# Residual tail and output stage spread over four engines, PE warm-up matmuls, and the head/normalisation order in the mixer

A Trainium2 kernel in raw Bass, reviewed for correctness before it was run.

## The reference

~~~python
import jax, jax.numpy as jnp
from jax import lax
import numpy as np
D_MODEL = 1024
BATCH = 1
SEQ = 512
DEPTH = 2
D_MIX = D_MODEL
D_RNN = D_MIX // 2
RNN_HEADS = 8
RNN_BLOCK = D_RNN // RNN_HEADS
CONV_WIDTH = 4
CONV_PAD = (2, 1)
LRU_C = 8.0
GLA_HEADS = 4
GLA_DV_TOTAL = D_MIX - D_RNN
GLA_DK_TOTAL = GLA_DV_TOTAL // 2
GLA_DV = GLA_DV_TOTAL // GLA_HEADS
GLA_DK = GLA_DK_TOTAL // GLA_HEADS
GLA_RANK = 16
GLA_TAU = 16.0
GLA_CHUNK = 64
D_FF = ((8 * D_MODEL + 2) // 3 + 255) // 256 * 256
D_IN = 2 * D_RNN + 2 * GLA_DK_TOTAL + 2 * GLA_DV_TOTAL + 2 * GLA_RANK
RMS_EPS = 1e-6
kernel_name = 'hymba_rglru_gla_encoder'
def rms_norm(x, gain):
    xf = x.astype(jnp.float32)
    y = xf * lax.rsqrt(jnp.mean(xf * xf, axis=-1, keepdims=True) + RMS_EPS)
    return (y * gain.astype(jnp.float32)).astype(x.dtype)
def centred_depthwise_conv(x, w, b):
    y = lax.conv_general_dilated(
        x, w[:, None, :], window_strides=(1,), padding=[CONV_PAD],
        dimension_numbers=('NWC', 'WIO', 'NWC'), feature_group_count=x.shape[-1])
    return y + b
def linear_scan(a, u, reverse):
    def combine(c1, c2):
        a1, b1 = c1
        a2, b2 = c2
        return a1 * a2, a2 * b1 + b2
    _, h = lax.associative_scan(combine, (a, u), axis=1, reverse=reverse)
    return h
def rg_lru(x, w_a, b_a, w_x, b_x, lam, reverse):
    B, S, _ = x.shape
    xf = x.astype(jnp.float32)
    xh = xf.reshape(B, S, RNN_HEADS, RNN_BLOCK)
    r = jax.nn.sigmoid(jnp.einsum('bshi,hij->bshj', xh, w_a.astype(jnp.float32)).reshape(B, S, D_RNN) + b_a)
    i = jax.nn.sigmoid(jnp.einsum('bshi,hij->bshj', xh, w_x.astype(jnp.float32)).reshape(B, S, D_RNN) + b_x)
    log_a = -LRU_C * r * jax.nn.softplus(-lam.astype(jnp.float32))
    a = jnp.exp(log_a)
    u = xf * i * jnp.sqrt(-jnp.expm1(2.0 * log_a))
    return linear_scan(a, u, reverse)
def gla_chunked(q, k, v, log_a):
    B, S, H, DK = q.shape
    DV = v.shape[-1]
    N = S // GLA_CHUNK
    q = q.astype(jnp.float32).reshape(B, N, GLA_CHUNK, H, DK)
    k = k.astype(jnp.float32).reshape(B, N, GLA_CHUNK, H, DK)
    v = v.astype(jnp.float32).reshape(B, N, GLA_CHUNK, H, DV)
    b = jnp.cumsum(log_a.astype(jnp.float32).reshape(B, N, GLA_CHUNK, H, DK), axis=2)
    b_last = b[:, :, -1]
    q_e = q * jnp.exp(b)
    k_e = k * jnp.exp(-b)
    scores = jnp.einsum('bnihd,bnjhd->bnhij', q_e, k_e)
    mask = jnp.tril(jnp.ones((GLA_CHUNK, GLA_CHUNK), dtype=bool))
    scores = jnp.where(mask, scores, 0.0)
    o_intra = jnp.einsum('bnhij,bnjhv->bnihv', scores, v)
    k_dec = k * jnp.exp(b_last[:, :, None] - b)
    u = jnp.einsum('bnjhd,bnjhv->bnhdv', k_dec, v)
    decay = jnp.exp(b_last)
    def step(state, inp):
        d, u_n = inp
        return d[..., None] * state + u_n, state
    _, s_prev = lax.scan(step, jnp.zeros((B, H, DK, DV), jnp.float32),
                         (jnp.moveaxis(decay, 1, 0), jnp.moveaxis(u, 1, 0)))
    s_prev = jnp.moveaxis(s_prev, 0, 1)
    o_inter = jnp.einsum('bnihd,bnhdv->bnihv', q_e, s_prev)
    return (o_intra + o_inter).reshape(B, S, H, DV)
def hybrid_mixer(h, w_in, conv_w, conv_b, lru_w_a, lru_b_a, lru_w_x, lru_b_x, lru_lambda,
                 rnn_out_norm, gla_w_gate, gla_b_gate, gla_out_norm, w_out):
    B, S, _ = h.shape
    proj = jnp.einsum('bsd,de->bse', h, w_in)
    p1 = D_RNN
    p2 = p1 + D_RNN
    p3 = p2 + GLA_DK_TOTAL
    p4 = p3 + GLA_DK_TOTAL
    p5 = p4 + GLA_DV_TOTAL
    p6 = p5 + GLA_DV_TOTAL
    p7 = p6 + GLA_RANK
    x_r, gate_r, q, k, v, g, lr_f, lr_b = jnp.split(proj, [p1, p2, p3, p4, p5, p6, p7], axis=-1)
    xc = centred_depthwise_conv(x_r, conv_w, conv_b)
    h_f = rg_lru(xc, lru_w_a[0], lru_b_a[0], lru_w_x[0], lru_b_x[0], lru_lambda[0], False)
    h_b = rg_lru(xc, lru_w_a[1], lru_b_a[1], lru_w_x[1], lru_b_x[1], lru_lambda[1], True)
    y_rnn = (h_f + h_b) * jax.nn.gelu(gate_r.astype(jnp.float32))
    y_rnn = rms_norm(y_rnn, rnn_out_norm).astype(h.dtype)
    qh = q.reshape(B, S, GLA_HEADS, GLA_DK) * (GLA_DK ** -0.5)
    kh = k.reshape(B, S, GLA_HEADS, GLA_DK)
    vh = v.reshape(B, S, GLA_HEADS, GLA_DV)
    la_f = jax.nn.log_sigmoid((jnp.einsum('bsr,re->bse', lr_f, gla_w_gate[0]) + gla_b_gate[0]).astype(jnp.float32)) / GLA_TAU
    la_b = jax.nn.log_sigmoid((jnp.einsum('bsr,re->bse', lr_b, gla_w_gate[1]) + gla_b_gate[1]).astype(jnp.float32)) / GLA_TAU
    la_f = la_f.reshape(B, S, GLA_HEADS, GLA_DK)
    la_b = la_b.reshape(B, S, GLA_HEADS, GLA_DK)
    o_f = gla_chunked(qh, kh, vh, la_f)
    o_b = jnp.flip(gla_chunked(jnp.flip(qh, 1), jnp.flip(kh, 1), jnp.flip(vh, 1), jnp.flip(la_b, 1)), 1)
    o = rms_norm(o_f + o_b, gla_out_norm)
    o = o * jax.nn.silu(g.astype(jnp.float32).reshape(B, S, GLA_HEADS, GLA_DV))
    y_gla = o.reshape(B, S, GLA_DV_TOTAL).astype(h.dtype)
    y = jnp.concatenate([y_rnn, y_gla], axis=-1)
    return jnp.einsum('bse,ed->bsd', y, w_out)
def swiglu(h, w_gate, w_up, w_down):
    a = jnp.einsum('bsd,df->bsf', h, w_gate)
    u = jnp.einsum('bsd,df->bsf', h, w_up)
    return jnp.einsum('bsf,fd->bsd', jax.nn.silu(a) * u, w_down)
def setup_inputs(seed: int = 0) -> dict:
    key = jax.random.key(seed)
    ks = jax.random.split(key, 24)
    L = DEPTH
    def nrm(k, shape, scale):
        return jax.random.normal(k, shape, jnp.float32) * scale
    def gain(k, shape):
        return 1.0 + nrm(k, shape, 0.02)
    u = jax.random.uniform(ks[10], (L, 2, D_RNN), jnp.float32, minval=0.9, maxval=0.999)
    a = u ** (1.0 / LRU_C)
    lam = jnp.log(a) - jnp.log1p(-a)
    return {
        'x': nrm(ks[0], (BATCH, SEQ, D_MODEL), 1.0),
        'mix_norm_pre': gain(ks[1], (L, D_MODEL)),
        'mix_norm_post': gain(ks[2], (L, D_MODEL)),
        'w_in': nrm(ks[3], (L, D_MODEL, D_IN), D_MODEL ** -0.5),
        'conv_w': nrm(ks[4], (L, CONV_WIDTH, D_RNN), CONV_WIDTH ** -0.5),
        'conv_b': nrm(ks[5], (L, D_RNN), 0.01),
        'lru_w_a': nrm(ks[6], (L, 2, RNN_HEADS, RNN_BLOCK, RNN_BLOCK), RNN_BLOCK ** -0.5),
        'lru_b_a': nrm(ks[7], (L, 2, D_RNN), 0.01),
        'lru_w_x': nrm(ks[8], (L, 2, RNN_HEADS, RNN_BLOCK, RNN_BLOCK), RNN_BLOCK ** -0.5),
        'lru_b_x': nrm(ks[9], (L, 2, D_RNN), 0.01),
        'lru_lambda': lam,
        'rnn_out_norm': gain(ks[11], (L, D_RNN)),
        'gla_w_gate': nrm(ks[12], (L, 2, GLA_RANK, GLA_DK_TOTAL), GLA_RANK ** -0.5),
        'gla_b_gate': nrm(ks[13], (L, 2, GLA_DK_TOTAL), 0.1),
        'gla_out_norm': gain(ks[14], (L, GLA_DV)),
        'w_out': nrm(ks[15], (L, D_MIX, D_MODEL), D_MIX ** -0.5),
        'ffn_norm_pre': gain(ks[16], (L, D_MODEL)),
        'ffn_norm_post': gain(ks[17], (L, D_MODEL)),
        'w_ffn_gate': nrm(ks[18], (L, D_MODEL, D_FF), D_MODEL ** -0.5),
        'w_ffn_up': nrm(ks[19], (L, D_MODEL, D_FF), D_MODEL ** -0.5),
        'w_ffn_down': nrm(ks[20], (L, D_FF, D_MODEL), D_FF ** -0.5),
    }
def reference(x, mix_norm_pre, mix_norm_post, w_in, conv_w, conv_b, lru_w_a, lru_b_a,
              lru_w_x, lru_b_x, lru_lambda, rnn_out_norm, gla_w_gate, gla_b_gate,
              gla_out_norm, w_out, ffn_norm_pre, ffn_norm_post, w_ffn_gate, w_ffn_up,
              w_ffn_down):
    for l in range(DEPTH):
        h = rms_norm(x, mix_norm_pre[l])
        m = hybrid_mixer(h, w_in[l], conv_w[l], conv_b[l], lru_w_a[l], lru_b_a[l],
                         lru_w_x[l], lru_b_x[l], lru_lambda[l], rnn_out_norm[l],
                         gla_w_gate[l], gla_b_gate[l], gla_out_norm[l], w_out[l])
        x = x + rms_norm(m, mix_norm_post[l])
        h = rms_norm(x, ffn_norm_pre[l])
        f = swiglu(h, w_ffn_gate[l], w_ffn_up[l], w_ffn_down[l])
        x = x + rms_norm(f, ffn_norm_post[l])
    return x
_drawn_inputs = setup_inputs
def setup_inputs(seed=0):
    import zlib
    import numpy as np
    out = dict(_drawn_inputs(seed))
    spreads = {}
    factors = {'lru_b_a': 28.504,
     'lru_b_x': 8.0,
     'rnn_out_norm': 8.666,
     'gla_out_norm': 14.314,
     'ffn_norm_post': 3.333}
    for name, (base, spread) in spreads.items():
        noise = np.random.default_rng([zlib.crc32(name.encode()), seed]).standard_normal(out[name].shape)
        drawn = base * np.exp(spread * noise) if base else spread * noise
        out[name] = __import__('jax').numpy.asarray(drawn.astype(out[name].dtype))
    for name, factor in factors.items():
        out[name] = (out[name] * factor).astype(out[name].dtype)
    return out
~~~

## The kernel before

This version passed the check below.

Parts that the change does not touch are left out, as marked.

~~~python
from contextlib import ExitStack
import concourse.bass as bass
from concourse import mybir
ALU = mybir.AluOpType
ACT = mybir.ActivationFunctionType
F32 = mybir.dt.float32
F32R = mybir.dt.float32r
U8 = mybir.dt.uint8
BF16 = mybir.dt.bfloat16
P = 128
EPS = 1e-6
LRU_C = 8.0
TAU = 16.0
CHUNK = 64
EXP_LN = "natural_log_exp_and_others"
SILU = "silu_and_others"
class Signal:
    def __init__(self, sem, per_layer, before=0):
        self.sem, self.per_layer, self.before = sem, per_layer, before
    def after(self, layer, n):
        return layer * self.per_layer + (n + self.before)
def trunk(nc, x, mix_norm_pre, mix_norm_post, w_in, conv_w, conv_b, lru_w_a, lru_b_a, lru_w_x,
          lru_b_x, lru_lambda, rnn_out_norm, gla_w_gate, gla_b_gate, gla_out_norm, w_out,
          ffn_norm_pre, ffn_norm_post, w_ffn_gate, w_ffn_up, w_ffn_down, out):
    LAYERS, D, D_IN = w_in.shape
    SEQ = x.shape[1]
    D_FF = w_ffn_gate.shape[2]
    D_RNN = conv_w.shape[2]
    RANK, DK_ALL = gla_w_gate.shape[2:]
    DV = gla_out_norm.shape[1]
    HEADS = (D - D_RNN) // DV
    DK = DK_ALL // HEADS
    assert (x.shape[0], SEQ, D, D_RNN, DK, DV, RANK) == (1, 512, 1024, 512, 64, 128, 16)
    NC = D // P
    NS = SEQ // P
    NR = D_RNN // P
    NF = D_FF // P
    PAIRS = HEADS // 2
    NDP = 2 * PAIRS
    NCH = SEQ // CHUNK
    q0 = 2 * D_RNN
    v0 = q0 + 2 * DK_ALL
    g0 = v0 + HEADS * DV
    XR, LR, QK, V, G, GR = 0, NR, NR + 1, NR + 5, NR + 9, NR + 13
    IN_COLS = [c * P for c in range(NR)] + [D_IN - P] + [q0 + c * P for c in range(4)] \
        + [v0 + c * P for c in range(HEADS)] + [g0 + c * P for c in range(HEADS)] \
        + [D_RNN + c * P for c in range(NR)]
    B_OUT = len(IN_COLS)
    B_FF = B_OUT + NC
    B_DOWN = B_FF + 2 * NF
    DOWN_UNITS = [8, 8, NF - 16]
    NB = B_DOWN + 3 * NC
    RAW, SPL = 2, 4
    GAP = SPL - 1
# ... lines 55 to 59 left out
    LOADS = [sum(slot(a, RAW) == s for a in range(NB)) for s in range(RAW)]
# ... lines 61 to 69 left out
    COL_TANH = n_rows
    COL_EXP = n_rows + 2 * NR
    n_cols = n_rows + 4 * NR
    ctx = ExitStack()
    with ctx:
        def sb(name, shape, dt=F32, stack=ctx):
            return stack.enter_context(nc.sbuf_tensor(name, shape, dt))
        def sem(name):
            return ctx.enter_context(nc.semaphore(name))
# ... lines 79 to 132 left out
        bank = [ctx.enter_context(nc.psum_tensor(f"bank{i}", [P, SEQ], F32)) for i in range(8)]
        X_BANKS = [4, 5]
        FIRST = [0, 1, 2, 3]
        IN_BANKS = FIRST + [4, 5] + (B_OUT - 6) * [0, 1]
        LRU_BANKS = [2, 3, 4, 5]
        T_BANKS = [6, 2, 3, 4]
        U_BANKS = [[2, 3], [4, 5]]
        S_BANKS = [[0, 1], [2, 3]]
        O_BANKS = [6, 4, 5, 0]
        OUT_BANKS = [2, 3]
        DOWN_BANKS = [4, 5]
        STAT = 7
        loaded = [Signal(sem(f"loaded{s}"), 16 * LOADS[s]) for s in range(RAW)]
        hi_made = signal("hi_made", NB)
        lo_made = signal("lo_made", NB, RAW)
        block_used = signal("block_used", NB, SPL)
        s_gain, s_par, s_out = sem("s_gain"), sem("s_par"), sem("s_out")
        s_x = [sem(f"s_x{n}") for n in range(NC // 2)]
        lru_loaded, gla_loaded = signal("lru_loaded", 4 * 16), signal("gla_loaded", 2 * 16)
        const_made, masks_made = sem("const_made"), sem("masks_made")
        gain_turned, par_turned, pcol_made, gain_made, sp_step, sp_exp = (
            sem(n) for n in ("gain_turned", "par_turned", "pcol_made", "gain_made", "sp_step", "sp_exp"))
        x_turned, y_turned, y_rows = sem("x_turned"), sem("y_turned"), sem("y_rows")
        par_made, lru_zeroed, scores_zeroed = signal("par_made", 2), signal("lru_zeroed", 2), signal("scores_zeroed", 1)
        x_made = signal("x_made", 2 * NC, NC)
        SQ_RNN, SQ_HEAD, SQ_POST, SQ_POST1, N_SQ = 0, 4, 8, 16, 24
        sq_made = signal("sq_made", N_SQ)
        xsq_made, xacc_made = signal("xsq_made", 2 * NC, NC), signal("xacc_made", 2 * (NC - 1), NC - 1)
        ST_HEAD, ST_POST, ST_PRE1, ST_POST1, N_ST = 2, 6, 8, 9, 11
        stat_mm = signal("stat_mm", N_ST)
        stat_read, rstd_made = signal("stat_read", 9, 1), signal("rstd_made", 9)
        H_Y, H_X1, H_X2 = 0, NC, 2 * NC
# ... lines 165 to 194 left out
        def _(sp_eng):
            def load_block(l, b, s, src, units=8):
                gap = free_after(b, RAW) if isinstance(b, int) else b + (1 - RAW)
                sp_eng.wait_ge(lo_made.sem, lo_made.after(l, gap))
                sp_eng.dma_start(raw[:, s, 0:units * P].rearrange("p (k c) -> p k c", k=units),
                                 src).then_inc(loaded[s].sem, 16)
# ... lines 201 to 223 left out
            with sp_eng.Fori(0, LAYERS) as l:
                for b in range(RAW, QK + 2):
                    load_block(l, b, slot(b, RAW), cols(w_in, l, IN_COLS[b]))
                sp_eng.wait_ge(lru_zeroed.sem, lru_zeroed.after(l, 2))
                for g, w in enumerate((lru_w_a, lru_w_x)):
                    for odd in range(2):
# ... lines 230 to 245 left out
                    k = 0
                    for j, units in enumerate(DOWN_UNITS):
                        b = B_DOWN + 3 * c + j
                        load_block(l, b, slot(b, RAW), w_ffn_down[l, k * P:(k + units) * P, bass.ds(c * P, P)]
                                   .rearrange("(k p) c -> p k c", p=P), units)
                        k += units
                with sp_eng.If(l < LAYERS - 1):
                    first_blocks(l + 1, nc.s_assert_within(
                        l + 1, 1, LAYERS - 1, skip_runtime_bounds_check_because="the last layer is left out"))
            for n in range(2 * NS):
                half, t = divmod(n, NS)
                sp_eng.wait_ge(y_rows, n + 1)
                sp_eng.dma_start(out[0, t * P:(t + 1) * P, half * 512:(half + 1) * 512],
                                 xs[:, t, half * 512:(half + 1) * 512]).then_inc(s_out, 16)
            sp_eng.wait_ge(s_out, 16 * 2 * NS)
        @block.gpsimd
        def _(pool):
            pool.memset(started[:], 0.0).then_inc(lo_made.sem, RAW)
            pool.memset(ones[:], 1.0).then_inc(const_made, 1)
            pool.memset(ident[:], 0.0).then_inc(const_made, 1)
            pool.memset(pre_gain[:, LAYERS, :], 0.0).then_inc(const_made, 1)
            pool.memset(reset[:], 1.0).then_inc(const_made, 1)
            pool.memset(mask32, 1.0).then_inc(const_made, 1)
# ... lines 269 to 286 left out
            def sum_squares(l, n_sq, n_acc):
                for c in range(1, NC):
# ... lines 289 to 291 left out
                    pool.tensor_tensor(y32[:, 0, :], sq[:, 0, :] if c == 1 else y32[:, 0, :], sq[:, c % 2, :],
                                       ALU.add).then_inc(xacc_made.sem, 1)
            def first_blocks(l):
                for b in range(SPL):
# ... lines 296 to 298 left out
            with pool.Fori(0, LAYERS) as l:
# ... lines 300 to 311 left out
                for c in range(1, NR):
                    pool.wait_ge(sq_made.sem, sq_made.after(l, SQ_RNN + c + 1))
                    if c > 1:
                        pool.wait_ge(yacc_made.sem, yacc_made.after(l, c - 1))
                    pool.tensor_tensor(y32[:, 0, :], sq[:, 0, :] if c == 1 else y32[:, 0, :], sq[:, c % 2, :],
                                       ALU.add).then_inc(yacc_made.sem, 1)
                for b in range(B_OUT + 2, B_OUT + NC + SPL):
                    rest_of(l, b)
                sum_squares(l, 0, 0)
                with pool.Fori(1, NF // 2) as i:
                    for j in range(4):
                        b = i * 4 + (B_FF + j)
                        rest(l, b, b + (1 - SPL), j)
                for b in range(B_DOWN, NB):
                    rest_of(l, b, DOWN_UNITS[(b - B_DOWN) % 3])
                with pool.If(l < LAYERS - 1):
                    first_blocks(l + 1)
                    sum_squares(l, NC, NC - 1)
        @block.scalar
        def _(act):
            def head(l, b, s, n_loads, gap, units=8):
                ring = loaded[s % RAW]
                act.wait_ge(ring.sem, ring.after(l, n_loads * 16 + 16))
                act.wait_ge(block_used.sem, block_used.after(l, gap))
                act.activation(w_hi[:, s, 0:units * P], raw[:, s % RAW, 0:units * P],
                               ACT.Copy).then_inc(hi_made.sem, 1)
            def head_of(l, b, units=8):
                head(l, b, slot(b, SPL), loads_before(b), free_after(b, SPL), units)
            def inverse_rms(l, n, mms, features, dst=rstd):
                act.wait_ge(stat_mm.sem, stat_mm.after(l, mms))
                act.activation(dst[:], bank[STAT][:], ACT.Ln, bias=EPS, scale=1.0 / features) \
                    .then_inc(stat_read.sem, 1)
                act.wait_ge(stat_read.sem, stat_read.after(l, n + 1))
                act.activation(dst[:], dst[:], ACT.Exp, scale=-0.5).then_inc(rstd_made.sem, 1)
            def split_x(l, c, n_x, gain):
                act.wait_ge(x_made.sem, x_made.after(l, n_x + c + 1))
                act.activation(h_hi[:, c, :], xT[:, c, :], ACT.Copy, scale=gain).then_inc(y_hi.sem, 1)
            def square_x(l, c, n_acc):
                if c >= 2:
                    act.wait_ge(xacc_made.sem, xacc_made.after(l, n_acc + max(1, c - 2)))
                act.activation(sq[:, c % 2, :], xT[:, c, :], ACT.Square).then_inc(xsq_made.sem, 1)
            def split_and_square_x(l, n_x, n_acc, gain):
                for c in range(NC):
                    split_x(l, c, n_x, gain(c))
                    square_x(l, c, n_acc)
            def split_hi(l, c, n):
                act.wait_ge(y32_made.sem, y32_made.after(l, n + 1))
                act.activation(h_hi[:, c, :], y32[:, c % 2, :], ACT.Copy).then_inc(y_hi.sem, 1)
            def square_of_output(l, c, n_m, n_acc):
                act.wait_ge(m_made.sem, m_made.after(l, n_m + c + 1))
                if c >= 2:
                    act.wait_ge(acc_made.sem, acc_made.after(l, n_acc + c - 1))
                act.activation(sq[:, c % 2, :], m[:, c, :], ACT.Square).then_inc(sq_made.sem, 1)
            def square_of_last(l, psum, n_acc):
                act.wait_ge(block_used.sem, block_used.after(l, NB if n_acc else B_FF))
                act.wait_ge(acc_made.sem, acc_made.after(l, n_acc + NC - 2))
                act.activation(sq[:, (NC - 1) % 2, :], bank[psum][:], ACT.Square) \
# ... lines 369 to 372 left out
            for n, signalled in enumerate((stat_read, z_abs, z_exp, z_log)):
                act.activation(begun[:, n:n + 1], ones[:, 0:1], ACT.Copy).then_inc(signalled.sem, 1)
            for b in range(RAW):
                head_of(0, b)
# ... lines 377 to 387 left out
            with act.Fori(0, LAYERS) as l:
# ... lines 389 to 440 left out
                act.activation(sg, sg, ACT.Silu).then_inc(sgate_made.sem, 1)
                act.wait_ge(in_made.sem, in_made.after(l, B_OUT))
                act.activation(gate_r, gate_r, ACT.Gelu_apprx_tanh).then_inc(gelu_made.sem, 1)
                head_of(l, B_OUT)
                head_of(l, B_OUT + 1)
                act.preload_act_table_set(EXP_LN)
                act.wait_ge(yrnn_made.sem, yrnn_made.after(l, 1))
                for c in range(NR):
                    if c >= 2:
                        act.wait_ge(yacc_made.sem, yacc_made.after(l, max(1, c - 2)))
                    act.activation(sq[:, c % 2, :], y_rnn[:, c, :], ACT.Square).then_inc(sq_made.sem, 1)
                inverse_rms(l, 1, ST_HEAD, D_RNN)
                head_of(l, B_OUT + 2)
                head_of(l, B_OUT + 3)
                for c in range(NR):
                    split_hi(l, c, H_Y + c)
                for h in range(HEADS):
                    act.wait_ge(o_mm.sem, o_mm.after(l, h + 1))
                    act.activation(sq[:, h % 2, :], bank[O_BANKS[h]][:], ACT.Square).then_inc(sq_made.sem, 1)
                    if h:
                        split_hi(l, NR + h - 1, NR + h - 1)
                    if h:
                        act.wait_ge(head_scaled.sem, head_scaled.after(l, h))
                    else:
                        act.wait_ge(y32_made.sem, y32_made.after(l, NR))
                    inverse_rms(l, 2 + h, ST_HEAD + h + 1, DV)
                split_hi(l, NC - 1, NC - 1)
                for c in range(NC):
                    head_of(l, B_OUT + c + SPL)
                    square_of_output(l, c, 0, 0) if c < NC - 1 else square_of_last(l, OUT_BANKS[c % 2], 0)
# ... lines 471 to 495 left out
                with act.If(l < LAYERS - 1):
                    head_of(l + 1, 1)
                    head_of(l + 1, 2)
                square_of_last(l, DOWN_BANKS[(NC - 1) % 2], NC - 1)
                with act.If(l < LAYERS - 1):
                    head_of(l + 1, 3)
                inverse_rms(l, 8, N_ST, D)
                with act.If(l < LAYERS - 1):
                    split_and_square_x(l, NC, NC - 1, lambda c: next_gain[:, c:c + 1])
        @block.tensor
        def _(pe):
            def passes(psum, s, unit, a_hi, a_lo, first, last):
                hi, lo = (w[:, s, unit * P:(unit + 1) * P] for w in (w_hi, w_lo))
                pe.matmul(psum, hi, a_hi, start=first, stop=False)
                pe.matmul(psum, hi, a_lo, start=False, stop=False)
                return pe.matmul(psum, lo, a_hi, start=False, stop=last)
            def project(l, b, s, psum, n_h=None):
                pe.wait_ge(lo_made.sem, lo_made.after(l, b + 1))
                if n_h is not None:
                    pe.wait_ge(y_lo.sem, y_lo.after(l, n_h))
                for k in range(NC):
                    last = passes(bank[psum][:], s, k, h_hi[:, k, :], h_lo[:, k, :], k == 0, k == NC - 1)
                last.then_inc(block_used.sem, 1)
            def project_first(l, b, n_h, n_acc, n_read):
                early = NC - 2
                for k in range(early):
                    pe.wait_ge(y_lo.sem, y_lo.after(l, n_h + k + 1))
                    for n in range(SPL):
                        if k == 0:
                            pe.wait_ge(lo_made.sem, lo_made.after(l, b + n + 1))
                        passes(bank[FIRST[n]][:], n, k, h_hi[:, k, :], h_lo[:, k, :], k == 0, False)
                stat(l, n_read, y32[:, 0, :], xacc_made.sem, xacc_made.after(l, n_acc), True, True)
                pe.wait_ge(y_lo.sem, y_lo.after(l, n_h + NC))
                for n in range(SPL):
                    for k in range(early, NC):
                        last = passes(bank[FIRST[n]][:], n, k, h_hi[:, k, :], h_lo[:, k, :], False, k == NC - 1)
                    last.then_inc(block_used.sem, 1)
            def stat(l, n_read, src, wait_sem, wait_value, first, last):
                if first:
                    pe.wait_ge(stat_read.sem, stat_read.after(l, n_read))
                pe.wait_ge(wait_sem, wait_value)
                pe.matmul(bank[STAT][:], ones[:], src, start=first, stop=last).then_inc(stat_mm.sem, 1)
            def turn4(dst, srcs, size=P):
                for i, src in enumerate(srcs):
                    last = pe.transpose(dst[:, i * P:(i + 1) * P], src, ident[:])
                return last
            pe.wait_ge(const_made, 1)
            pe.matmul(bank[6][:, 0:P], ones[:], ones[:], start=True, stop=True).then_inc(block_used.sem, SPL)
            pe.matmul(bank[6][:, 0:P], ones[:], ones[:], start=True, stop=True).then_inc(z_mm.sem, z_mm.before)
            pe.wait_ge(const_made, 6)
            pe.wait_ge(s_gain, 16)
# ... lines 547 to 549 left out
            for c in range(NC):
                pe.wait_ge(s_x[c // 2], 16)
                if c >= 2:
                    pe.wait_ge(x_made.sem, c - 1)
                for t in range(NS):
                    last = pe.transpose(bank[X_BANKS[c % 2]][:, t * P:(t + 1) * P], xs[:, t, c * P:(c + 1) * P], ident[:])
                last.then_inc(x_turned, 1)
            pe.wait_ge(s_par, 16 * 11)
            for l in range(LAYERS):
                last = pe.transpose(bank[6][:, l * P:l * P + n_rows], prow[:, l, :], ident[0:n_rows, 0:n_rows])
            last.then_inc(par_turned, 1)
            with pe.Fori(0, LAYERS) as l:
# ... lines 562 to 570 left out
                for c in range(NR):
                    pe.wait_ge(conv_step.sem, conv_step.after(l, 4 * (c + 1)))
                    for d in range(2):
                        for g in range(2):
                            if c:
                                pe.wait_ge(lru_sig.sem, lru_sig.after(l, 4 * (c - 1) + 2 * d + g + 1))
                            pe.matmul(bank[LRU_BANKS[2 * d + g]][:], lru_w[:, g, d, c, :], xc[:, c, :],
                                      start=True, stop=True).then_inc(lru_mm.sem, 1)
                pe.wait_ge(gla_loaded.sem, gla_loaded.after(l, 32))
                for k in range(NDP):
# ... lines 581 to 615 left out
                def score(h):
# ... lines 617 to 619 left out
                    for d in range(2):
# ... lines 621 to 623 left out
                        last.then_inc(score_mm.sem, 1)
                def output(h):
                    pair, odd = divmod(h, 2)
                    dst = bank[O_BANKS[h]]
# ... lines 628 to 640 left out
                    last.then_inc(o_mm.sem, 1)
                def head_stat(h):
                    stat(l, 2 + h, sq[:, h % 2, :], sq_made.sem, sq_made.after(l, SQ_HEAD + h + 1), True, True)
                def project_out(b, ks):
                    for k in ks:
                        pe.wait_ge(y_lo.sem, y_lo.after(l, H_Y + k + 1))
                        last = passes(bank[OUT_BANKS[(b - B_OUT) % 2]][:], slot(b, SPL), k, h_hi[:, k, :], h_lo[:, k, :],
                                      k == 0, k == NC - 1)
                    if k == NC - 1:
                        last.then_inc(block_used.sem, 1)
                pe.wait_ge(v_made.sem, v_made.after(l, NS))
                for k in range(NDP - 1):
                    turn_k_dec(k)
# ... lines 654 to 659 left out
                project_in(GR + 3)
                chunk_products(2)
                pe.wait_ge(in_made.sem, in_made.after(l, B_OUT))
                score(0)
                chunk_products(3)
                pe.wait_ge(state_made.sem, state_made.after(l, 3 * (NCH - 1)))
                score(1)
                output(0)
                score(2)
                stat(l, 1, y32[:, 0, :], yacc_made.sem, yacc_made.after(l, NR - 1), True, True)
                pe.wait_ge(state_made.sem, state_made.after(l, state_made.per_layer))
                output(1)
                head_stat(0)
                score(3)
                output(2)
                head_stat(1)
                output(3)
                head_stat(2)
                pe.wait_ge(lo_made.sem, lo_made.after(l, B_OUT + 2))
                project_out(B_OUT, range(NR))
                head_stat(3)
                project_out(B_OUT + 1, range(NR))
                project_out(B_OUT, range(NR, NC))
                project_out(B_OUT + 1, range(NR, NC))
                for b in range(B_OUT + 2, B_FF):
                    pe.wait_ge(m_made.sem, m_made.after(l, b - B_OUT - 1))
                    pe.wait_ge(lo_made.sem, lo_made.after(l, b + 1))
                    project_out(b, range(NC))
                stat(l, 6, y32[:, 0, :], acc_made.sem, acc_made.after(l, NC - 1), True, False)
                stat(l, 6, sq[:, (NC - 1) % 2, :], sq_made.sem, sq_made.after(l, SQ_POST + NC), False, True)
                project_first(l, B_FF, H_X1, NC - 1, 7)
                with pe.Fori(1, NF // 2) as i:
                    for j in range(2):
                        pe.wait_ge(gate_scaled.sem, gate_scaled.after(l, i * 2 + (j - 1)))
                        project(l, i * 4 + (B_FF + 2 * j), 2 * j, 2 * j)
                        pe.wait_ge(up_scaled.sem, up_scaled.after(l, i * 2 + (j - 1)))
                        project(l, i * 4 + (B_FF + 2 * j + 1), 2 * j + 1, 2 * j + 1)
                with pe.Fori(0, NC // 4) as i:
                    for j in range(4):
                        psum = DOWN_BANKS[j % 2]
                        pe.wait_ge(m_made.sem, m_made.after(l, i * 4 + (NC + j - 1)))
                        k = 0
                        for n, units in enumerate(DOWN_UNITS):
                            pe.wait_ge(lo_made.sem, lo_made.after(l, i * 12 + (B_DOWN + 3 * j + n + 1)))
                            pe.wait_ge(glo_made.sem, glo_made.after(l, k + units - (n == 2)))
                            for u in range(units):
                                if k == NF - 1:
                                    pe.wait_ge(glo_made.sem, glo_made.after(l, NF))
                                last = passes(bank[psum][:], (3 * j + n) % SPL, u, g_hi[:, k, :], g_lo[:, k, :],
                                              k == 0, k == NF - 1)
                                k += 1
                            last.then_inc(block_used.sem, 1)
                stat(l, 8, y32[:, 0, :], acc_made.sem, acc_made.after(l, 2 * (NC - 1)), True, False)
                stat(l, 8, sq[:, (NC - 1) % 2, :], sq_made.sem, sq_made.after(l, SQ_POST1 + NC), False, True)
            for n in range(2 * NS):
                half, t = divmod(n, NS)
                if t == 0:
                    pe.wait_ge(x_made.sem, x_made.after(LAYERS, 4 * half + 4 - NC))
                if n >= 4:
                    pe.wait_ge(y_rows, n - 3)
                turn4(bank[n % 4], [xT[:, 4 * half + i, t * P:(t + 1) * P] for i in range(4)]) \
                    .then_inc(y_turned, 1)
        @block.vector
        def _(dve):
            def rest_of_x(l, c, n, gain):
                dve.wait_ge(y_hi.sem, y_hi.after(l, n + c + 1))
                dve.scalar_tensor_tensor(h_lo[:, c, :], xT[:, c, :], gain, h_hi[:, c, :].bitcast(F32),
                                         ALU.mult, ALU.subtract).then_inc(y_lo.sem, 1)
            dve.memset(carrier[:, 0:1], 0.0).then_inc(m_made.sem, 2)
            dve.memset(carrier[:, 2:3], 0.0).then_inc(z_min.sem, 1)
            dve.wait_ge(const_made, 11)
            dve.tensor_copy(mask[:], mask32).then_inc(masks_made, 1)
            dve.wait_ge(gain_turned, 1)
            dve.tensor_copy(pre_gain[:, 0:LAYERS, :],
                            bank[STAT][:, 0:LAYERS * NC].rearrange("p (l c) -> p l c", l=LAYERS)).then_inc(gain_made, 1)
            dve.wait_ge(gain_made, 1)
            for c in range(NC + 1):
                if c < NC:
                    dve.wait_ge(x_turned, c + 1)
                    dve.tensor_copy(xT[:, c, :], bank[X_BANKS[c % 2]][:]).then_inc(x_made.sem, 1)
                if c:
                    rest_of_x(0, c - 1, -NC, pre_gain[:, 0, c - 1:c])
# ... lines 742 to 763 left out
            dve.tensor_scalar(pcol[:, :, COL_EXP:COL_EXP + 2 * NR], sp[:, 7], -LRU_C, None,
                              ALU.mult).then_inc(pcol_made, 1)
            dve.wait_ge(pcol_made, LAYERS + 2)
            def col(name, k=0):
                k += rows[name]
                return par[:, k:k + 1]
            def split_lo(l, c, n):
                dve.wait_ge(y_hi.sem, y_hi.after(l, n + 1))
                dve.tensor_tensor(h_lo[:, c, :], y32[:, c % 2, :], h_hi[:, c, :].bitcast(F32),
                                  ALU.subtract).then_inc(y_lo.sem, 1)
            def normalise(l, n, chunks, src, gain, n_rstd):
                dve.wait_ge(rstd_made.sem, rstd_made.after(l, n_rstd + 1))
                for c in range(chunks):
                    if c >= 2:
# ... lines 778 to 783 left out
            def take_output(l, c, b, psum, n, n_sq):
                dve.wait_ge(block_used.sem, block_used.after(l, b + 1))
                if c == NC - 1:
                    dve.wait_ge(sq_made.sem, sq_made.after(l, n_sq + NC))
                dve.tensor_copy(m[:, c, :], bank[psum][:]).then_inc(m_made.sem, 1)
                if c == NC - 1:
                    return
                dve.wait_ge(sq_made.sem, sq_made.after(l, n_sq + c + 1))
                if c == 0:
                    dve.tensor_copy(y32[:, 0, :], sq[:, 0, :]).then_inc(acc_made.sem, 1)
                else:
                    dve.wait_ge(acc_made.sem, acc_made.after(l, n + c))
                    dve.tensor_tensor(y32[:, 0, :], y32[:, 0, :], sq[:, c % 2, :], ALU.add).then_inc(acc_made.sem, 1)
            def add_branch(l, n, gain, n_rstd, n_h=0, h_gain=None):
                dve.wait_ge(rstd_made.sem, rstd_made.after(l, n_rstd + 1))
                dve.wait_ge(m_made.sem, m_made.after(l, n + NC))
                for c in range(NC + 2):
                    if c < NC:
                        dve.scalar_tensor_tensor(m[:, c, :], m[:, c, :], col(gain, c), rstd[:],
                                                 ALU.mult, ALU.mult).then_inc(m_scaled.sem, 1)
                    if 1 <= c <= NC:
                        dve.wait_ge(m_scaled.sem, m_scaled.after(l, n + c))
                        dve.tensor_tensor(xT[:, c - 1, :], xT[:, c - 1, :], m[:, c - 1, :],
                                          ALU.add).then_inc(x_made.sem, 1)
                    if c >= 2 and h_gain is not None:
                        rest_of_x(l, c - 2, n_h, h_gain(c - 2))
            with dve.Fori(0, LAYERS) as l:
                dve.wait_ge(y_lo.sem, y_lo.after(l, 0))
                dve.tensor_copy(par[:].rearrange("p (o n) -> p o n", o=1), pcol[:, bass.ds(l, 1), :]) \
                    .then_inc(par_made.sem, 1)
                dve.tensor_copy(next_gain[:].rearrange("p (o n) -> p o n", o=1), pre_gain[:, bass.ds(l + 1, 1), :]) \
                    .then_inc(par_made.sem, 1)
                dve.memset(mix[96:P, 33, :], 0.0).then_inc(lru_zeroed.sem, 1)
                dve.memset(at(44, 4), 0.0).then_inc(lru_zeroed.sem, 1)
                def take_in(b, dst):
                    rows_ = slice(96, P) if b == LR else slice(0, P)
                    dve.wait_ge(block_used.sem, block_used.after(l, b + 1))
                    dve.tensor_tensor(dst, bank[IN_BANKS[b]][rows_, :], rstd_h[rows_, :],
                                      ALU.mult).then_inc(in_made.sem, 1)
                dve.wait_ge(rstd_made.sem, rstd_made.after(l, 1))
                for c in range(NR):
                    take_in(XR + c, x_r[:, c, :])
                take_in(LR, lr)
                dve.wait_ge(par_made.sem, par_made.after(l, 2))
                for c in range(NR):
                    dve.wait_ge(in_made.sem, in_made.after(l, XR + c + 1))
                    dve.tensor_scalar(xc[:, c, :], x_r[:, c, :], col("conv_w", 2 * NR + c), col("conv_b", c),
                                      ALU.mult, ALU.add).then_inc(conv_step.sem, 1)
                    for n, (tap, shift) in enumerate(((0, -2), (1, -1), (3, 1))):
                        lo, hi = max(0, -shift), SEQ - max(0, shift)
                        dve.wait_ge(conv_step.sem, conv_step.after(l, 4 * c + n + 1))
                        dve.scalar_tensor_tensor(xc[:, c, lo:hi], x_r[:, c, lo + shift:hi + shift],
                                                 col("conv_w", tap * NR + c), xc[:, c, lo:hi],
                                                 ALU.mult, ALU.add).then_inc(conv_step.sem, 1)
                    take_in(QK + c, qk[:, c, :])
                for k in range(NDP):
                    dve.wait_ge(z_mm.sem, z_mm.after(l, k + 1))
                    dve.tensor_scalar(kdec[:, k, :], bank[T_BANKS[k]][:], col("gla_b", k), 0.0,
                                      ALU.add, ALU.min).then_inc(z_min.sem, 1)
                take_in(V, vT[:, 0, :])
                dve.wait_ge(z_log.sem, z_log.after(l, NDP))
# ... lines 845 to 848 left out
                for k in range(NDP):
                    dve.wait_ge(la_made.sem, la_made.after(l, k + 1))
                    seq = kdec[:, k, :] if k < PAIRS else kdec[:, k, ::-1]
                    dve.tensor_tensor_scan(seq, reset[:], seq, 0.0, ALU.mult, ALU.add).then_inc(b_made.sem, 1)
                    if k == 0:
                        take_in(V + 1, vT[:, 1, :])
# ... lines 855 to 913 left out
                def scans(d):
                    dve.wait_ge(rnn_u[d].sem, rnn_u[d].after(l, 1))
                    for c in range(NR):
                        a, u = (z[:, d * NR + c, :] if d == 0 else z[:, d * NR + c, ::-1] for z in (rnn_r, rnn_i))
                        dve.tensor_tensor_scan(u, a, u, 0.0, ALU.mult, ALU.add).then_inc(scan_made.sem, 1)
                def take_k_dec(k):
                    dve.wait_ge(kd_turned.sem, kd_turned.after(l, k + 1))
# ... lines 921 to 938 left out
                dve.wait_ge(scan_made.sem, scan_made.after(l, 8))
                dve.tensor_tensor(group(rnn_i, 0), group(rnn_i, 0), group(rnn_i, 1), ALU.add).then_inc(hsum_made.sem, 1)
                take_in(GR + 3, gate_r[:, 3, :])
                make_states(2)
                dve.wait_ge(scores_zeroed.sem, scores_zeroed.after(l, 1))
                keep(0)
                make_states(3)
                keep(1)
                dve.wait_ge(hsum_made.sem, hsum_made.after(l, 1))
                dve.wait_ge(gelu_made.sem, gelu_made.after(l, 1))
                dve.tensor_tensor(y_rnn, group(rnn_i, 0), gate_r, ALU.mult).then_inc(yrnn_made.sem, 1)
                dve.wait_ge(block_used.sem, block_used.after(l, B_OUT))
                keep(2)
                normalise(l, H_Y, NR, y_rnn, "rnn_norm", 1)
                dve.wait_ge(sgate_made.sem, sgate_made.after(l, 1))
                for h in range(HEADS):
                    n = H_Y + NR + h
                    dve.wait_ge(rstd_made.sem, rstd_made.after(l, 3 + h))
                    dve.wait_ge(y_lo.sem, y_lo.after(l, n - 1))
                    dve.scalar_tensor_tensor(y32[:, h % 2, :], bank[O_BANKS[h]][:], col("gla_norm"), rstd[:],
                                             ALU.mult, ALU.mult).then_inc(head_scaled.sem, 1)
                    dve.wait_ge(head_scaled.sem, head_scaled.after(l, h + 1))
                    dve.tensor_tensor(y32[:, h % 2, :], y32[:, h % 2, :], sg[:, h, :], ALU.mult) \
                        .then_inc(y32_made.sem, 1)
                    if h == 0:
                        keep(3)
                    split_lo(l, NR + h, n)
                for c in range(NC):
                    take_output(l, c, B_OUT + c, OUT_BANKS[c % 2], 0, SQ_POST)
                add_branch(l, 0, "mix_post", 6, H_X1, lambda c: col("ffn_pre", c))
                with dve.Fori(0, NF // 2) as i:
                    dve.wait_ge(rstd_made.sem, rstd_made.after(l, 8))
                    for j in range(2):
                        f = i * 2 + j
                        b = i * 4 + (B_FF + 2 * j)
# ... lines 974 to 983 left out
                        dve.wait_ge(ghi_made.sem, ghi_made.after(l, f + 1))
                        dve.tensor_tensor(g_lo[:, bass.ds(f, 1), :], y32[:, j:j + 1, :],
                                          g_hi[:, bass.ds(f, 1), :].bitcast(F32), ALU.subtract) \
                            .then_inc(glo_made.sem, 1)
                dve.wait_ge(glo_made.sem, glo_made.after(l, NF))
                for c in range(NC):
                    take_output(l, c, B_DOWN + 3 * c + 2, DOWN_BANKS[c % 2], NC - 1, SQ_POST1)
                with dve.If(l < LAYERS - 1):
                    add_branch(l, NC, "ffn_post", 8, H_X2, lambda c: next_gain[:, c:c + 1])
                with dve.If(l == LAYERS - 1):
                    add_branch(l, NC, "ffn_post", 8)
            for n in range(2 * NS):
                half, t = divmod(n, NS)
                dve.wait_ge(y_turned, n + 1)
                dve.tensor_copy(xs[:, t, half * 512:(half + 1) * 512], bank[n % 4][:]).then_inc(y_rows, 1)
_INS = ['x', 'mix_norm_pre', 'mix_norm_post', 'w_in', 'conv_w', 'conv_b', 'lru_w_a', 'lru_b_a', 'lru_w_x',
        'lru_b_x', 'lru_lambda', 'rnn_out_norm', 'gla_w_gate', 'gla_b_gate', 'gla_out_norm', 'w_out',
        'ffn_norm_pre', 'ffn_norm_post', 'w_ffn_gate', 'w_ffn_up', 'w_ffn_down']
def kernel(**inputs):
    import numpy as np
    import concourse.bacc as bacc
    from concourse.bass_utils import run_bass_kernel_spmd
    nc = bacc.Bacc("TRN2", target_bir_lowering=False, num_devices=1)
    arrays, args = {}, []
    for name in _INS:
        a = np.ascontiguousarray(inputs[name])
        arrays[f"in_{name}"] = a
        args.append(nc.dram_tensor(f"in_{name}", a.shape, mybir.dt.from_np(a.dtype), kind="ExternalInput").ap())
    shape = arrays["in_x"].shape
    args.append(nc.dram_tensor("out_x", shape, F32, kind="ExternalOutput").ap())
# ... lines 1014 to 1017 left out
~~~

## The change

The last layer's closing residual moves out of the layer loop: the vector engine scales every chunk and adds the even ones, and GpSimd adds the odd ones. PE transposes each chunk into the four PSUM banks of its half as it arrives, and the vector and scalar engines share the copies out. In the mixer, the RNN statistic, the head statistics, `keep(3)` and the first head's square are reordered so that PE waits less. Dummy matmuls into an idle bank keep the PE clock up while the post-norms run.

~~~diff
--- before.py
+++ after.py
@@ -37,8 +37,9 @@
     NF = D_FF // P
     PAIRS = HEADS // 2
     NDP = 2 * PAIRS
     NCH = SEQ // CHUNK
+    LAST = LAYERS - 1
     q0 = 2 * D_RNN
     v0 = q0 + 2 * DK_ALL
     g0 = v0 + HEADS * DV
     XR, LR, QK, V, G, GR = 0, NR, NR + 1, NR + 5, NR + 9, NR + 13
@@ -151,9 +152,10 @@
         lru_loaded, gla_loaded = signal("lru_loaded", 4 * 16), signal("gla_loaded", 2 * 16)
         const_made, masks_made = sem("const_made"), sem("masks_made")
         gain_turned, par_turned, pcol_made, gain_made, sp_step, sp_exp = (
             sem(n) for n in ("gain_turned", "par_turned", "pcol_made", "gain_made", "sp_step", "sp_exp"))
-        x_turned, y_turned, y_rows = sem("x_turned"), sem("y_turned"), sem("y_rows")
+        x_turned, y_turned, x_odd, y_even, y_odd = (
+            sem(n) for n in ("x_turned", "y_turned", "x_odd", "y_even", "y_odd"))
         par_made, lru_zeroed, scores_zeroed = signal("par_made", 2), signal("lru_zeroed", 2), signal("scores_zeroed", 1)
         x_made = signal("x_made", 2 * NC, NC)
         SQ_RNN, SQ_HEAD, SQ_POST, SQ_POST1, N_SQ = 0, 4, 8, 16, 24
         sq_made = signal("sq_made", N_SQ)
@@ -251,13 +253,13 @@
                         k += units
                 with sp_eng.If(l < LAYERS - 1):
                     first_blocks(l + 1, nc.s_assert_within(
                         l + 1, 1, LAYERS - 1, skip_runtime_bounds_check_because="the last layer is left out"))
-            for n in range(2 * NS):
-                half, t = divmod(n, NS)
-                sp_eng.wait_ge(y_rows, n + 1)
-                sp_eng.dma_start(out[0, t * P:(t + 1) * P, half * 512:(half + 1) * 512],
-                                 xs[:, t, half * 512:(half + 1) * 512]).then_inc(s_out, 16)
+            for half in range(2):
+                for t in range(NS):
+                    sp_eng.wait_ge(y_odd if t % 2 else y_even, half * NS // 2 + t // 2 + 1)
+                    sp_eng.dma_start(out[0, t * P:(t + 1) * P, half * 512:(half + 1) * 512],
+                                     xs[:, t, half * 512:(half + 1) * 512]).then_inc(s_out, 16)
             sp_eng.wait_ge(s_out, 16 * 2 * NS)
         @block.gpsimd
         def _(pool):
             pool.memset(started[:], 0.0).then_inc(lo_made.sem, RAW)
@@ -326,8 +328,11 @@
                     rest_of(l, b, DOWN_UNITS[(b - B_DOWN) % 3])
                 with pool.If(l < LAYERS - 1):
                     first_blocks(l + 1)
                     sum_squares(l, NC, NC - 1)
+            for c in range(1, NC, 2):
+                pool.wait_ge(m_scaled.sem, m_scaled.after(LAST, NC + c + 1))
+                pool.tensor_tensor(xT[:, c, :], xT[:, c, :], m[:, c, :], ALU.add).then_inc(x_odd, 1)
         @block.scalar
         def _(act):
             def head(l, b, s, n_loads, gap, units=8):
                 ring = loaded[s % RAW]
@@ -451,15 +456,13 @@
                     act.activation(sq[:, c % 2, :], y_rnn[:, c, :], ACT.Square).then_inc(sq_made.sem, 1)
                 inverse_rms(l, 1, ST_HEAD, D_RNN)
                 head_of(l, B_OUT + 2)
                 head_of(l, B_OUT + 3)
-                for c in range(NR):
-                    split_hi(l, c, H_Y + c)
                 for h in range(HEADS):
                     act.wait_ge(o_mm.sem, o_mm.after(l, h + 1))
                     act.activation(sq[:, h % 2, :], bank[O_BANKS[h]][:], ACT.Square).then_inc(sq_made.sem, 1)
-                    if h:
-                        split_hi(l, NR + h - 1, NR + h - 1)
+                    for c in (range(NR) if h == 0 else [NR + h - 1]):
+                        split_hi(l, c, c)
                     if h:
                         act.wait_ge(head_scaled.sem, head_scaled.after(l, h))
                     else:
                         act.wait_ge(y32_made.sem, y32_made.after(l, NR))
@@ -501,8 +504,13 @@
                     head_of(l + 1, 3)
                 inverse_rms(l, 8, N_ST, D)
                 with act.If(l < LAYERS - 1):
                     split_and_square_x(l, NC, NC - 1, lambda c: next_gain[:, c:c + 1])
+            for half in range(2):
+                act.wait_ge(y_turned, half + 1)
+                for t in range(1, NS, 2):
+                    act.activation(xs[:, t, half * 512:(half + 1) * 512], bank[NS * half + t][:], ACT.Copy) \
+                        .then_inc(y_odd, 1)
         @block.tensor
         def _(pe):
             def passes(psum, s, unit, a_hi, a_lo, first, last):
                 hi, lo = (w[:, s, unit * P:(unit + 1) * P] for w in (w_hi, w_lo))
@@ -529,8 +537,12 @@
                 for n in range(SPL):
                     for k in range(early, NC):
                         last = passes(bank[FIRST[n]][:], n, k, h_hi[:, k, :], h_lo[:, k, :], False, k == NC - 1)
                     last.then_inc(block_used.sem, 1)
+            def keep_warm(n):
+                for _ in range(n):
+                    pe.matmul(bank[6][:, 0:P], ones[:], ones[:], start=True, stop=True)
+            WARM = 22
             def stat(l, n_read, src, wait_sem, wait_value, first, last):
                 if first:
                     pe.wait_ge(stat_read.sem, stat_read.after(l, n_read))
                 pe.wait_ge(wait_sem, wait_value)
@@ -665,29 +677,30 @@
                 pe.wait_ge(state_made.sem, state_made.after(l, 3 * (NCH - 1)))
                 score(1)
                 output(0)
                 score(2)
-                stat(l, 1, y32[:, 0, :], yacc_made.sem, yacc_made.after(l, NR - 1), True, True)
                 pe.wait_ge(state_made.sem, state_made.after(l, state_made.per_layer))
                 output(1)
-                head_stat(0)
+                stat(l, 1, y32[:, 0, :], yacc_made.sem, yacc_made.after(l, NR - 1), True, True)
                 score(3)
                 output(2)
+                head_stat(0)
+                output(3)
                 head_stat(1)
-                output(3)
-                head_stat(2)
                 pe.wait_ge(lo_made.sem, lo_made.after(l, B_OUT + 2))
                 project_out(B_OUT, range(NR))
+                head_stat(2)
+                project_out(B_OUT + 1, range(NR))
                 head_stat(3)
-                project_out(B_OUT + 1, range(NR))
                 project_out(B_OUT, range(NR, NC))
                 project_out(B_OUT + 1, range(NR, NC))
                 for b in range(B_OUT + 2, B_FF):
                     pe.wait_ge(m_made.sem, m_made.after(l, b - B_OUT - 1))
                     pe.wait_ge(lo_made.sem, lo_made.after(l, b + 1))
                     project_out(b, range(NC))
                 stat(l, 6, y32[:, 0, :], acc_made.sem, acc_made.after(l, NC - 1), True, False)
                 stat(l, 6, sq[:, (NC - 1) % 2, :], sq_made.sem, sq_made.after(l, SQ_POST + NC), False, True)
+                keep_warm(WARM)
                 project_first(l, B_FF, H_X1, NC - 1, 7)
                 with pe.Fori(1, NF // 2) as i:
                     for j in range(2):
                         pe.wait_ge(gate_scaled.sem, gate_scaled.after(l, i * 2 + (j - 1)))
@@ -710,16 +723,19 @@
                                 k += 1
                             last.then_inc(block_used.sem, 1)
                 stat(l, 8, y32[:, 0, :], acc_made.sem, acc_made.after(l, 2 * (NC - 1)), True, False)
                 stat(l, 8, sq[:, (NC - 1) % 2, :], sq_made.sem, sq_made.after(l, SQ_POST1 + NC), False, True)
-            for n in range(2 * NS):
-                half, t = divmod(n, NS)
-                if t == 0:
-                    pe.wait_ge(x_made.sem, x_made.after(LAYERS, 4 * half + 4 - NC))
-                if n >= 4:
-                    pe.wait_ge(y_rows, n - 3)
-                turn4(bank[n % 4], [xT[:, 4 * half + i, t * P:(t + 1) * P] for i in range(4)]) \
-                    .then_inc(y_turned, 1)
+                keep_warm(WARM)
+            for c in range(NC):
+                half, i = divmod(c, NC // 2)
+                if c % 2:
+                    pe.wait_ge(x_odd, c // 2 + 1)
+                else:
+                    pe.wait_ge(x_made.sem, x_made.after(LAST, NC + c // 2 + 1))
+                for t in range(NS):
+                    last = pe.transpose(bank[NS * half + t][:, i * P:(i + 1) * P], xT[:, c, t * P:(t + 1) * P], ident[:])
+                if i == NC // 2 - 1:
+                    last.then_inc(y_turned, 1)
         @block.vector
         def _(dve):
             def rest_of_x(l, c, n, gain):
                 dve.wait_ge(y_hi.sem, y_hi.after(l, n + c + 1))
@@ -793,21 +809,23 @@
                     dve.tensor_copy(y32[:, 0, :], sq[:, 0, :]).then_inc(acc_made.sem, 1)
                 else:
                     dve.wait_ge(acc_made.sem, acc_made.after(l, n + c))
                     dve.tensor_tensor(y32[:, 0, :], y32[:, 0, :], sq[:, c % 2, :], ALU.add).then_inc(acc_made.sem, 1)
-            def add_branch(l, n, gain, n_rstd, n_h=0, h_gain=None):
+            def scale_branch(c, gain):
+                dve.scalar_tensor_tensor(m[:, c, :], m[:, c, :], col(gain, c), rstd[:], ALU.mult, ALU.mult) \
+                    .then_inc(m_scaled.sem, 1)
+            def add_to_x(l, c, n):
+                dve.wait_ge(m_scaled.sem, m_scaled.after(l, n + c + 1))
+                dve.tensor_tensor(xT[:, c, :], xT[:, c, :], m[:, c, :], ALU.add).then_inc(x_made.sem, 1)
+            def add_branch(l, n, gain, n_rstd, n_h, h_gain):
                 dve.wait_ge(rstd_made.sem, rstd_made.after(l, n_rstd + 1))
                 dve.wait_ge(m_made.sem, m_made.after(l, n + NC))
-                for c in range(NC + 2):
+                for c in range(NC + 1):
                     if c < NC:
-                        dve.scalar_tensor_tensor(m[:, c, :], m[:, c, :], col(gain, c), rstd[:],
-                                                 ALU.mult, ALU.mult).then_inc(m_scaled.sem, 1)
-                    if 1 <= c <= NC:
-                        dve.wait_ge(m_scaled.sem, m_scaled.after(l, n + c))
-                        dve.tensor_tensor(xT[:, c - 1, :], xT[:, c - 1, :], m[:, c - 1, :],
-                                          ALU.add).then_inc(x_made.sem, 1)
-                    if c >= 2 and h_gain is not None:
-                        rest_of_x(l, c - 2, n_h, h_gain(c - 2))
+                        scale_branch(c, gain)
+                        add_to_x(l, c, n)
+                    if c:
+                        rest_of_x(l, c - 1, n_h, h_gain(c - 1))
             with dve.Fori(0, LAYERS) as l:
                 dve.wait_ge(y_lo.sem, y_lo.after(l, 0))
                 dve.tensor_copy(par[:].rearrange("p (o n) -> p o n", o=1), pcol[:, bass.ds(l, 1), :]) \
                     .then_inc(par_made.sem, 1)
@@ -949,8 +967,9 @@
                 dve.tensor_tensor(y_rnn, group(rnn_i, 0), gate_r, ALU.mult).then_inc(yrnn_made.sem, 1)
                 dve.wait_ge(block_used.sem, block_used.after(l, B_OUT))
                 keep(2)
                 normalise(l, H_Y, NR, y_rnn, "rnn_norm", 1)
+                keep(3)
                 dve.wait_ge(sgate_made.sem, sgate_made.after(l, 1))
                 for h in range(HEADS):
                     n = H_Y + NR + h
                     dve.wait_ge(rstd_made.sem, rstd_made.after(l, 3 + h))
@@ -959,10 +978,8 @@
                                              ALU.mult, ALU.mult).then_inc(head_scaled.sem, 1)
                     dve.wait_ge(head_scaled.sem, head_scaled.after(l, h + 1))
                     dve.tensor_tensor(y32[:, h % 2, :], y32[:, h % 2, :], sg[:, h, :], ALU.mult) \
                         .then_inc(y32_made.sem, 1)
-                    if h == 0:
-                        keep(3)
                     split_lo(l, NR + h, n)
                 for c in range(NC):
                     take_output(l, c, B_OUT + c, OUT_BANKS[c % 2], 0, SQ_POST)
                 add_branch(l, 0, "mix_post", 6, H_X1, lambda c: col("ffn_pre", c))
@@ -989,14 +1006,18 @@
                 for c in range(NC):
                     take_output(l, c, B_DOWN + 3 * c + 2, DOWN_BANKS[c % 2], NC - 1, SQ_POST1)
                 with dve.If(l < LAYERS - 1):
                     add_branch(l, NC, "ffn_post", 8, H_X2, lambda c: next_gain[:, c:c + 1])
-                with dve.If(l == LAYERS - 1):
-                    add_branch(l, NC, "ffn_post", 8)
-            for n in range(2 * NS):
-                half, t = divmod(n, NS)
-                dve.wait_ge(y_turned, n + 1)
-                dve.tensor_copy(xs[:, t, half * 512:(half + 1) * 512], bank[n % 4][:]).then_inc(y_rows, 1)
+            dve.wait_ge(rstd_made.sem, rstd_made.after(LAST, 9))
+            dve.wait_ge(m_made.sem, m_made.after(LAST, 2 * NC))
+            for c in range(0, NC, 2):
+                scale_branch(c, "ffn_post")
+                scale_branch(c + 1, "ffn_post")
+                add_to_x(LAST, c, NC)
+            for half in range(2):
+                dve.wait_ge(y_turned, half + 1)
+                for t in range(0, NS, 2):
+                    dve.tensor_copy(xs[:, t, half * 512:(half + 1) * 512], bank[NS * half + t][:]).then_inc(y_even, 1)
 _INS = ['x', 'mix_norm_pre', 'mix_norm_post', 'w_in', 'conv_w', 'conv_b', 'lru_w_a', 'lru_b_a', 'lru_w_x',
         'lru_b_x', 'lru_lambda', 'rnn_out_norm', 'gla_w_gate', 'gla_b_gate', 'gla_out_norm', 'w_out',
         'ffn_norm_pre', 'ffn_norm_post', 'w_ffn_gate', 'w_ffn_up', 'w_ffn_down']
 def kernel(**inputs):
~~~

## The check

The check is the build for the chip, then a run in the instruction-level simulator with its race detector on. The run must end, and the outputs must be finite and agree with the reference within bounds. The ways it can end:

A. it passes
B. a data race: two accesses to the same memory (SBUF, PSUM or DRAM) that nothing orders, a PSUM bank conflict among them
C. a semaphore race: a wait that different increments can meet, or an increment or clear that is not ordered with a wait and can change what the wait sees
D. deadlock or hang: instructions wait on each other for ever, whether the build finds the cycle, the simulator stops, or the run times out
E. NaN or inf turns up in an output or on the way
F. wrong values: finite, but they differ from the reference by more than the check allows
G. a read of memory that was never written or still holds another tile's data, or an access out of bounds
H. the build refuses the kernel: no space, an operand or instruction that the hardware rules do not allow, or a check of the builder such as low-precision accumulation
I. the chip stops the program with an error

## The review, before the run

The tail replaces one chain with several, so its counts come first.

**`x_made`.** It has 16 per layer and 8 before. Before the tail it stands at 8 + 16 + 8 = 32. The tail adds four, from even chunks only. PE waits `x_made.after(LAST, NC + c // 2 + 1)`, which is 33 to 36. Odd chunks use `x_odd` 1 to 4, raised only by Pool. Pool's waits `m_scaled.after(LAST, NC + c + 1)` match the order in which DVE issues `scale_branch(c)` and `scale_branch(c + 1)`. The two engines write disjoint chunks of `xT`.

**Output semaphores.** `y_turned` is raised at c = 3 and c = 7, after all four banks of that half have their four column blocks. `y_even` and `y_odd` each get two per half. SP waits `half * NS // 2 + t // 2 + 1`, giving 1, 2 and then 3, 4 on each. `s_out` still totals 128.

**Tail banks.** Half 0 fills banks 0–3 and half 1 fills banks 4–7, so copies of half 0 never meet PE writes.
- Bank 7 was last read by ACT's Ln. `rstd_made` follows that, DVE waits for it, and PE waits for DVE's adds.
- Banks 4 and 5 were read by `take_output` and `square_of_last`. `m_made`, and `sq_made` through the last `stat`, order those reads.
- Banks 0–3 were drained before the down projection finished.

**`keep_warm`.** It writes `bank[6][:, 0:P]` with `start=True, stop=True`. The last earlier readers of bank 6 are those of head 0. ACT's square of head 0 is waited for by `head_stat(0)`. DVE's head scaling is followed by its own `head_scaled` wait and later by `acc_made`, which the preceding `stat` awaits. No other engine touches bank 6 in the FFN. Per the Trainium skill's PSUM page, a start flag clears bits in that bank only, so the bank 7 sum is safe.

**Mixer order, as a deadlock hunt.**
- PE now runs score(2), output(1), stat 1, score(3), output(2), head_stat(0), output(3), head_stat(1).
- Stat 1 needs `yacc_made`, then ACT squares, then `yrnn_made`. DVE issues that after keep(1) and before keep(2), so output(1) cannot block it.
- ACT takes head 0's square before `split_hi` of chunks 0–3. It needs only `o_mm` 1, which PE raises before stat 1.
- DVE's `normalise` then gets its `y_hi`, runs `keep(3)`, and output(3) follows. score(3) is already past on PE.
- head_stat(2) needs `stat_read` 4 and `sq_made` 7; head_stat(3) needs 5 and 8. Neither depends on a later PE instruction.
- The stat order, and so the `stat_mm` numbering, is unchanged.

**Reused buffers in the mixer.**
- `sq[:, 0, :]` is overwritten by head 0's square only after `inverse_rms(l, 1, ...)` waits for stat 1, which waited for Pool's third add.
- `rstd` is overwritten for head 0 only after `y32_made` reaches NR.
- `keep(3)` reads score(3), which PE issues after output(1), so an alternating score buffer would be free.
- `project_out` into banks 2 and 3 still follows output(3), hence keep(3).

**`add_branch`.** The loop over `NC + 1` covers `rest_of_x` 0 to 7. Each add waits for its own scale. All scales precede the eighth `x_made`, so the next write of `rstd` is safe.

**Numerics and shapes.** The sums are the same. ACT Copy from fp32 PSUM into fp32 SBUF is an ordinary full-bank read. Pool reads only SBUF.

**Least trust: where `xs` lives.** Its allocation is not shown, and on-chip memory is reused heavily. DVE used to write all of `xs` after its own last add. Now ACT may write `xs[:, 3, 0:512]` once chunks 0–3 are turned, while later chunks of `m` are still being scaled or added. If `xs` shared bytes with `m`, that would be a race. Sharing with the dead FFN activations, or a separate allocation, is safe: PE has finished those reads before `y_turned`. Nothing shown suggests the overlap with `m`.

Chances: A 84%, B 7%, C 1%, D 3%, E 0.5%, F 2%, G 1%, H 1%, I 0.5%.

Forecast: A

## The result

The version passed the check.

## Why

The run shows that the whole version passes. It does not isolate any one place, so the account below rests on the lines printed above. The slips named were not run.

**Counts in the tail.** `x_made` gains 16 a layer over a base of 8. It stood at 40 after the last layer before, and now ends at 36, because in the tail only DVE's even-chunk adds raise it. PE's even waits, `x_made.after(LAST, NC + c // 2 + 1)`, are 33, 34, 35 and 36. Its odd waits, `x_odd` at `c // 2 + 1`, are 1 to 4, each raised once by GpSimd. Had the even wait been `NC + c + 1`, c = 4 would have waited for 37, which never comes, and the run would hang.

**Two adders on `xT`.** DVE writes even chunks and GpSimd odd ones, so they never meet. GpSimd's wait `m_scaled.after(LAST, NC + c + 1)` counts scales, and DVE issues them in chunk order: c, then c + 1. Each count therefore names its chunk. Without that wait, GpSimd could read a chunk of `m` before or while DVE scales it in place, which is a race.

**All eight banks.** Half 0 uses banks 0–3 and half 1 uses banks 4–7, from `bank[NS * half + t]`. Copies of half 0 never share a bank with PE's later writes. In a half, DVE takes the banks of even t and ACT those of odd t. Bank 7 was last read by ACT's Ln. PE's first write there follows `x_made` 35, and DVE's adds follow `rstd_made.after(LAST, 9)`. With only four banks, as before, PE would need a wait on the copies; the old `y_rows` wait did that work.

**Output copies.** `y_turned` rises only at the last chunk of a half, so each copy sees four complete column blocks. `y_even` and `y_odd` each reach 2 and then 4, and SP's waits are 1 to 4 on each. Because each has a single writer, no other engine's increment can satisfy them. A shared counter would have let SP send a row its copier had not finished.

**Warm-up matmuls.** They write `bank[6][:, 0:P]`, which head 0's output used. The ACT square is ordered by `head_stat(0)`. DVE's read is ordered by its `head_scaled` wait and then by `acc_made`, which the preceding `stat` awaits. Bank 7 is a different bank, and a start flag clears only its own. Choosing bank 3 after the output projection, or bank 5 after the down projection, could have put the dummy writes beside DVE's copy of the last chunk in `take_output`, which PE has not awaited at that point.

**Head order.** In PE's code order, stat 1 follows output(1), head_stat(0) follows output(2), and head_stat(1) follows output(3). ACT takes head 0's square before splitting chunks 0–3, and needs only `o_mm` 1. That comes from output(0), ahead of stat 1. DVE's `keep(3)` comes after `normalise` and needs score(3). PE reaches score(3) after stat 1, whose result `normalise` already awaited. No printed wait was found that points to a later instruction that waits back on it. Leaving `keep(3)` behind head 0 while also placing head_stat(0) after output(3) would close a cycle, if output(3) awaits `keep(3)`.

**Not settled.** The allocations of `xs` and `m` and the bodies of `keep` and `output` are not printed. ACT may now write part of `xs` while later chunks of `m` are still in use. The pass tells that the race detector reported nothing; the code above does not prove that they are disjoint.

## On a chip

The pass says nothing about speed: whether 22 dummy matmuls keep the PE clock up is open, and the Trainium skill's SBUF page says that a vector instruction with two SBUF inputs and a GpSimd instruction that reads SBUF block each other, so the split of the residual adds may gain less than it seems. No chip run is shown. A PSUM collision on the chip would be an error by the skill's PSUM page, and in the code the bank split together with the `y_turned` waits keeps the copies apart from PE.

## The review in hindsight

The forecast was right. The deciding step was counting the tail: `x_made` at 33 to 36 for even chunks, `x_odd` 1 to 4 for odd ones, and two increments a half on `y_even` and `y_odd`. The second was the walk through PE, ACT and DVE in the new mixer order, which looked for a wait that points forward and found none.

The step "`project_out` into banks 2 and 3 still follows output(3), hence keep(3)" rests on a wait inside `output` that is not printed. It is plausible, since output(3) needs the masked scores, and the pass agrees with it, but the review stated it as fact.

Naming `xs` as the place of least trust was sound. The change really does let ACT write `xs` earlier, relative to `m`, than DVE's single chain did, and no printed line gives their addresses.

## What to carry to other kernels

When work of one engine is divided among several, recount every semaphore whose producer changed, and check that each count still names one chunk and has one ordered writer. An order that used to come from one engine doing all the work must be replaced, for instance by a wait, or by separate buffers where it only guarded reuse of memory, so look for memory that is now written earlier than before. When statements are moved on several engines at once, walk each engine's list and check that every wait points to something already issued or independent of the waiter. For dummy matmuls choose a bank that holds no data still wanted and that no other engine touches in that stretch, and check also that its earlier reads are ordered before them.
